# A change to a kernel

A Trainium2 kernel in raw Bass. Each change is traced through the code before it is run; then its result is given, and at the end why.

## The inputs

From the reference program:

~~~python
D_MODEL = 1024
BATCH = 1
SEQ = 256
DEPTH = 2
N_A = DEPTH // 2
N_B = DEPTH - N_A
N_DENSE = (DEPTH + 1) // 2
N_MOE = DEPTH // 2
MEM_LEN = 256
HEAD_DIM = 64
MEM_HEADS = 4
MEM_DIM = MEM_HEADS * HEAD_DIM
MIX_DIM = D_MODEL - MEM_DIM
GLA_HEADS = 4
GLA_DV = MIX_DIM // GLA_HEADS
GLA_DK = GLA_DV // 2
GLA_KDIM = GLA_HEADS * GLA_DK
GLA_GATE_RANK = 16
GLA_GATE_NORM = 16.0
GLA_CHUNK = 64
DIFF_HEADS = MIX_DIM // (2 * HEAD_DIM)
DIFF_VDIM = 2 * HEAD_DIM
Q_BLOCK = 128
ROPE_THETA = 10000.0
FFN_DENSE = 2816
N_EXPERTS = 8
TOP_K = 2
FFN_EXPERT = 3584
MOE_BLOCK = 256
EPS = 1e-6
A_SPLITS = (GLA_KDIM, 2 * GLA_KDIM, 2 * GLA_KDIM + MIX_DIM, 2 * GLA_KDIM + 2 * MIX_DIM,
            2 * GLA_KDIM + 2 * MIX_DIM + GLA_GATE_RANK)
W_IN_A = 2 * GLA_KDIM + 2 * MIX_DIM + GLA_GATE_RANK + MEM_DIM
W_IN_B = MIX_DIM + MEM_DIM
kernel_name = "yoco_gla_diffattn_moe_memory"
_drawn_inputs = setup_inputs
def setup_inputs(seed: int = 0) -> dict:
    key = jax.random.key(seed)
    ks = list(jax.random.split(key, 32))
    it = iter(ks)
    def normal(shape, scale):
        return jax.random.normal(next(it), shape, jnp.float32) * scale
    def w(shape, fan_in):
        return normal(shape, fan_in ** -0.5)
    def gain(shape):
        return 1.0 + normal(shape, 0.02)
    return {
        "x": normal((BATCH, SEQ, D_MODEL), 1.0),
        "mem": normal((BATCH, MEM_LEN, D_MODEL), 1.0),
        "g_mix": gain((DEPTH, D_MODEL)),
        "g_ffn": gain((DEPTH, D_MODEL)),
        "w_mem_kv": w((DEPTH, D_MODEL, 2 * MEM_DIM), D_MODEL),
        "w_out": w((DEPTH, D_MODEL, D_MODEL), D_MODEL),
        "w_in_a": w((N_A, D_MODEL, W_IN_A), D_MODEL),
        "w_gk_up": w((N_A, GLA_GATE_RANK, GLA_KDIM), GLA_GATE_RANK),
        "b_gk": normal((N_A, GLA_KDIM), 0.01),
        "g_gla": gain((N_A, GLA_DV)),
        "g_kv": gain((D_MODEL,)),
        "w_kv": w((D_MODEL, 2 * MIX_DIM), D_MODEL),
        "w_in_b": w((N_B, D_MODEL, W_IN_B), D_MODEL),
        "lambda_q1": normal((N_B, HEAD_DIM), 0.1),
        "lambda_k1": normal((N_B, HEAD_DIM), 0.1),
        "lambda_q2": normal((N_B, HEAD_DIM), 0.1),
        "lambda_k2": normal((N_B, HEAD_DIM), 0.1),
        "g_subln": gain((N_B, DIFF_VDIM)),
        "w_dense_gate": w((N_DENSE, D_MODEL, FFN_DENSE), D_MODEL),
        "w_dense_up": w((N_DENSE, D_MODEL, FFN_DENSE), D_MODEL),
        "w_dense_down": w((N_DENSE, FFN_DENSE, D_MODEL), FFN_DENSE),
        "w_router": w((N_MOE, D_MODEL, N_EXPERTS), D_MODEL),
        "w_exp_gate": w((N_MOE, N_EXPERTS, D_MODEL, FFN_EXPERT), D_MODEL),
        "w_exp_up": w((N_MOE, N_EXPERTS, D_MODEL, FFN_EXPERT), D_MODEL),
        "w_exp_down": w((N_MOE, N_EXPERTS, FFN_EXPERT, D_MODEL), FFN_EXPERT),
        "g_final": gain((D_MODEL,)),
    }
def setup_inputs(seed=0):
    import zlib
    import numpy as np
    out = dict(_drawn_inputs(seed))
    spreads = {}
    factors = {'b_gk': 8.0, 'g_kv': 3.203, 'g_subln': 2.723, 'g_final': 2.809}
    for name, (base, spread) in spreads.items():
        noise = np.random.default_rng([zlib.crc32(name.encode()), seed]).standard_normal(out[name].shape)
        drawn = base * np.exp(spread * noise) if base else spread * noise
        out[name] = __import__('jax').numpy.asarray(drawn.astype(out[name].dtype))
    for name, factor in factors.items():
        out[name] = (out[name] * factor).astype(out[name].dtype)
    return out
~~~

## The kernel

This version passes the check below. Parts that the changes do not touch are left out, as marked.

~~~python
import math
from contextlib import ExitStack
import concourse.bass as bass
from concourse import mybir
F32 = mybir.dt.float32
F32R = mybir.dt.float32r
U32 = mybir.dt.uint32
I32 = mybir.dt.int32
ALU = mybir.AluOpType
ACT = mybir.ActivationFunctionType
AX = mybir.AxisListType
P = 128
D = 1024
S = 256
KT = D // P
TT = S // P
# ... lines 17 to 22 left out
F_DENSE, F_EXP, NE = 2816, 3584, 8
# ... lines 24 to 30 left out
C_ID, C_IOTA, C_STRICT, C_CAUSAL, C_GLA, C_ROPE, C_EPS = 0, 128, 384, 512, 640, 704, 832
C_N = 833
def prefill_slots(w):
    slots, first = [], {}
    def add(stage, src, k0, kt, n0, n):
        first.setdefault(stage, len(slots))
        slots.append((src, k0, kt, n0, n))
# ... lines 38 to 44 left out
    for base in (768, 1536):
        add("in_a", w["w_in_a"][0], 0, 4, base, 512)
        add("in_a", w["w_in_a"][0], 4, 4, base, 512)
        add("in_a", w["w_in_a"][0], 0, 8, base + 512, 256)
# ... lines 49 to 53 left out
    n = F_DENSE // 256
    for i in range(n + 1):
        if i < n:
            add("dense", w["w_dense_gate"][0], 0, 8, 256 * i, 256)
            add("dense", w["w_dense_up"][0], 0, 8, 256 * i, 256)
        if i > 0:
            add("dense", w["w_dense_down"][0], 2 * (i - 1), 2, 0, D)
    blocks("in_b", w["w_in_b"][0], 2)
    blocks("kv", w["w_kv"], 3)
    for pair in (3, 0, 1, 2):
        add("out_b", w["w_out"][1], 2 * pair, 2, 0, D)
    add("router", w["w_router"][0], 0, 8, 0, NE)
    first["experts"] = len(slots)
    return slots, first
W_QMEM = 2 * GH * GDK + 2 * MIX + RANK
STEPS = F_EXP // 512
PER_EXPERT = 6 * STEPS
def trunk(nc, x, mem, g_mix, g_ffn, w_mem_kv, w_out, w_in_a, w_gk_up, b_gk, g_gla, g_kv, w_kv, w_in_b,
          lambda_q1, lambda_k1, lambda_q2, lambda_k2, g_subln, w_dense_gate, w_dense_up, w_dense_down,
          w_router, w_exp_gate, w_exp_up, w_exp_down, g_final, consts, out):
    W = dict(w_mem_kv=w_mem_kv, w_out=w_out, w_in_a=w_in_a, w_kv=w_kv, w_in_b=w_in_b,
             w_dense_gate=w_dense_gate, w_dense_up=w_dense_up, w_dense_down=w_dense_down, w_router=w_router)
    slots, first = prefill_slots(W)
    NPRE = first["experts"]
    routed_rows = nc.dram_tensor("routed_rows", ((NE + 1) * P, D), F32).ap()
    normed_rows = nc.dram_tensor("normed_rows", (S, D), F32).ap()
    with ExitStack() as ctx:
        def sb(name, shape, dt=F32):
            return ctx.enter_context(nc.sbuf_tensor(name, shape, dt))
        def sem(name):
            return ctx.enter_context(nc.semaphore(name))
# ... lines 85 to 93 left out
        act_hi = sb("act_hi", [P, KT, S], F32R)
        act_lo = sb("act_lo", [P, KT, S], F32R)
# ... lines 96 to 99 left out
        SCATTER_BANKS = (3, 7, 0, 7)
        ps = ctx.enter_context(nc.psum_tensor("ps", [P, 8, 512], F32))
        sb("split_pad", [P, 184])
        with ExitStack() as prefill:
# ... lines 104 to 107 left out
            T = sbp("T", [P, 8, D])
            v_tok = sbp("v_tok", [P, TT, MIX])
            kmT = sbp("kmT", [P, 2, 2, S])
            vm = sbp("vm", [P, 2, TT, MEM_DIM])
            qmT = sbp("qmT", [P, 2, S])
# ... lines 113 to 116 left out
            f_hi = sbp("f_hi", [P, 2, 2, S], F32R)
            f_lo = sbp("f_lo", [P, 2, 2, S], F32R)
# ... lines 119 to 121 left out
        ohT = sb("ohT", [P, S], F32R)
# ... lines 123 to 125 left out
        xg_hi, xg_lo = act_hi[:, :, 0:P], act_lo[:, :, 0:P]
        h_hi, h_lo = ([buf[:, 4 * i:4 * i + 4, P:S] for i in range(2)] for buf in (act_hi, act_lo))
        ident = cst[:, C_ID:C_ID + P]
# ... lines 129 to 147 left out
        f_gate, f_h = T[:, 0, 0:512], T[:, 1, 0:512]
# ... lines 149 to 162 left out
        logT = sc[0:NE, 2, 0:S]
# ... lines 164 to 174 left out
        h_ready = sem("h_ready")
        turned = sem("turned")
        turn_hi = sem("turn_hi")
        turn_lo = sem("turn_lo")
# ... lines 179 to 181 left out
        tile0_done = sem("tile0_done")
# ... lines 183 to 191 left out
        add_done = sem("add_done")
# ... lines 193 to 207 left out
        u_score = sem("u_score")
        u_max = sem("u_max")
        u_exp = sem("u_exp")
        u_prob = sem("u_prob")
        u_turned = sem("u_turned")
        u_pT = sem("u_pT")
        u_val = sem("u_val")
# ... lines 215 to 220 stand in the diff
        lam_a = sem("lam_a")
        logits_out = sem("logits_out")
        logits_turned = sem("logits_turned")
        top_d = sem("top_d")
        top_e = sem("top_e")
        chosen = sem("chosen")
        ranks = sem("ranks")
# ... lines 228 to 268 left out
        HALVES = (slice(0, 3), slice(3, 6))
        def unit_keys(u):
            kind, _, _, t = units[u]
            return S if kind == "mem" else P * (t + 1)
        def unit_scores_bank(u):
            if u < NU0:
                b = (2, 6)[u % 2]
                return ps[:, b:b + 2, 0:S]
# ... lines 277 to 281 left out
        def unit_query(u, i):
            kind, _, h, t = units[u]
            ts = slice(P * t, P * t + P)
            if u < NU0:
                return qmT[HEAD_DIM * i:HEAD_DIM * i + HEAD_DIM, h, ts]
            if kind == "mem":
                return qmT[:, h, ts] if i == 0 else qm_tok[:, t, P * h:P * h + P]
            return qT[:, h, ts] if i == 0 else q_raw[:, t, P * h:P * h + P]
        def unit_key(u, i):
            kind, l, h, _ = units[u]
            if u < NU0:
# ... lines 293 to 299 stand in the diff
                return ps[:, 2 * r, :], ps[:, 2 * r + 1, 0:256]
            return ps[:, 2 + r, :], None
        def heads_bank(part):
            two, one = ((0, 1), (2, 3))[part]
            return ps[:, two, :], ps[:, one, 0:S]
        block = ctx.enter_context(nc.Block())
        @block.sync
        def _(sp):
            with nc.allow_non_contiguous_dma(reason="the identity is a block of the constants"):
                sp.dma_start(ident, consts[:, C_ID:C_ID + P]).then_inc(ident_in, 16)
# ... lines 310 to 323 left out
            def expert_loads(sweep):
                base = NPRE + sweep * NE * PER_EXPERT
                with sp.Fori(0, NE) as e:
                    u = 0
                    for j in range(STEPS + 1):
                        for wgt in ((w_exp_gate, w_exp_up) if j < STEPS else ()):
                            for half in range(2):
                                s = base + u
# ... lines 332 to 343 left out
                        for half in (range(2) if j > 0 else ()):
                            s = base + u
# ... lines 346 to 353 left out
            over = sp.value_load(flag[0:1, 0:1], min_val=0, max_val=S)
# ... lines 355 to 364 left out
        def _(pool):
# ... lines 366 to 376 left out
            for n, used in zip(range(1, len(gains)), (2, 6, 8, 10, 12)):
# ... lines 378 to 382 left out
                pool.wait_ge(h_ready, used)
# ... lines 384 to 404 left out
        def _(act):
# ... lines 406 to 411 left out
            def split_to(end):
                for s in range(split[0], end):
                    kt, n = slot_shape(s)
                    act.wait_ge(raw_in[s % RAW], 16 * (s // RAW + 1))
                    if s >= SPLIT:
                        act.wait_ge(slot_used, s - SPLIT + 1)
                    nc.scalar.activation(w_hi[:, s % SPLIT, 0:kt * n], raw[:, s % RAW, 0:kt * n], ACT.Copy)\
                      .then_inc(hi_ready, 1)
                split[0] = max(split[0], end)
            turns = [0]
            def turn(tiles=range(TT)):
                n = turns[0]
                for t in tiles:
                    for half in range(2):
                        act.wait_ge(turned, 4 * n + 2 * t + half + 1)
                        nc.scalar.activation(
                            act_hi[:, 4 * half:4 * half + 4, P * t:P * t + P],
                            ps[:, turn_bank(n, t, half), :].rearrange("p (k n) -> p k n", k=4), ACT.Copy).then_inc(turn_hi, 1)
# ... lines 430 to 442 stand in the diff
                nc.scalar.activation(dst, src, func, scale=scale).then_inc(proj_out, 1)
            def unit_exp(u):
                nk = unit_keys(u)
                act.wait_ge(u_max, u + 1)
                for i in range(2):
                    c = 2 * (u % 3) + i
# ... lines 449 to 451 left out
            def unit_copy(u):
                n = 2 * S if units[u][0] == "mem" else unit_keys(u)
                act.wait_ge(u_turned, u + 1)
                nc.scalar.activation(pT[:, u % 2, 0:n], unit_turn_bank(u)[:, 0:n], ACT.Copy)\
                  .then_inc(u_pT, 1)
            def unit_square(u):
                kind, _, h, t = units[u]
                if kind == "diff":
                    act.wait_ge(u_out, u + 1)
                    hs = slice(DV * h, DV * h + DV)
                    nc.scalar.activation(diff_sq[:, t, hs], diff_o[:, t, hs], ACT.Square,
                                         accum_out=hss[:, DH * t + h:DH * t + h + 1]).then_inc(diff_sqs, 1)
            turn(range(0, 1))
            split_to(1)
            turn(range(1, TT))
# ... lines 467 to 469 left out
            norm(x_in, (16, 16))
# ... lines 471 to 474 left out
            turn()
            split_to(4 + 3)
            a = first["in_a"]
            act.wait_ge(one_row, 1)
            proj(a + 1, gd[0:RANK, 0:S], ps[0:RANK, 4, 0:S])
            proj(a + 2, qmT[:, :, :], ps[:, 5, :].rearrange("p (m s) -> p m s", m=2), scale=HEAD_DIM ** -0.5)
            act.wait_ge(gk_logit, 1)
            nc.scalar.activation(ge.rearrange("p (b n) -> p b n", b=2), ps[0:GDK, 6:8, :], ACT.Copy).then_inc(gk_act, 1)
# ... lines 483 to 490 left out
            def tile_out(done, n, dst, src, func=ACT.Copy):
# ... lines 492 to 534 left out
            nc.scalar.activation(hrms[:, 0:TT * GH], hss[:, 0:TT * GH], ACT.Sqrt, bias=eps, scale=1.0 / GDV)\
              .then_inc(gla_rms, 1)
            prime(ACT.Silu)
            split_to(a + 14)
            turn(range(0, 1))
            tile_out(slot_used, a + 11, H[:, 1, 0:512], ps[:, 6, :], ACT.Silu)
            tile_out(slot_used, a + 12, H[:, 1, 512:768], ps[:, 3, 0:256], ACT.Silu)
# ... lines 542 to 568 stand in the diff
                    act.wait_ge(block0_done, n)
                else:
                    act.wait_ge(slot_used, last_slot + 1)
                for dst, src in moves:
                    ins = nc.scalar.activation(dst, src, ACT.Copy, scale=scale)
                ins.then_inc(proj_out, 1)
            def rope_evacuate(r):
                t = r % 2
                ts = slice(P * t, P * t + P)
                four, two = rope_banks(r)
                act.wait_ge(rope_turned, r + 1)
                lower, upper = slice(0, HEAD_DIM), slice(HEAD_DIM, P)
                if r < 2:
                    qm = ps[:, 2 * r + 1, 256:512]
                    nc.scalar.activation(qmT[lower, :, ts], qm[lower].rearrange("p (m n) -> p m n", m=2), ACT.Copy)
                    nc.scalar.activation(qm_tok[upper, t, :], qm[upper], ACT.Copy)
                    nc.scalar.activation(qT[lower, 0:4, ts], four[lower].rearrange("p (m n) -> p m n", m=4), ACT.Copy)
                    nc.scalar.activation(q_raw[upper, t, 0:512], four[upper], ACT.Copy)
                    nc.scalar.activation(qT[lower, 4:6, ts], two[lower].rearrange("p (m n) -> p m n", m=2), ACT.Copy)
                    nc.scalar.activation(q_raw[upper, t, 512:768], two[upper], ACT.Copy).then_inc(rope_out, 1)
                elif r < 4:
                    nc.scalar.activation(kT[:, 0:4, ts], four.rearrange("p (m n) -> p m n", m=4), ACT.Copy)\
                      .then_inc(rope_out, 1)
                else:
# ... lines 593 to 601 stand in the diff
            evacuate(1, 0, b + 1, (q_raw[:, 0, 0:512], ps[:, 4, :]), scale=q_scale)
            split_to(b + 4)
            evacuate(1, 1, b + 1, (q_raw[:, 1, 0:512], ps[:, 5, :]), scale=q_scale)
            split_to(k + 1)
            evacuate(2, 0, b + 3, (q_raw[:, 0, 512:768], ps[:, 6, 0:256]), (qm_tok[:, 0, :], ps[:, 6, 256:512]),
                     scale=q_scale)
            turn(range(0, 1))
# ... lines 609 to 611 left out
            turn(range(1, TT))
# ... lines 613 to 649 left out
            nc.scalar.activation(act_hi[:, 6:8, :], ps[:, 7, :].rearrange("p (k n) -> p k n", k=2), ACT.Copy)\
# ... lines 651 to 665 left out
            def heads_high(part):
                two, one = heads_bank(part)
                act.wait_ge(heads_turned, part + 1)
                nc.scalar.activation(act_hi[:, 3 * part:3 * part + 2, :], two.rearrange("p (h n) -> p h n", h=2), ACT.Copy)
                nc.scalar.activation(act_hi[:, 3 * part + 2, :], one, ACT.Copy).then_inc(heads_hi, 1)
# ... lines 671 to 682 left out
            norm(add_done, (10, 12))
            turn()
# ... lines 685 to 687 left out
            def gathered(sweep, e):
                for half in range(2):
                    act.wait_ge(disp, sweep * 2 * NE + 2 * e + half + 1)
                    nc.scalar.activation(xg_hi[:, 4 * half:4 * half + 4, :],
                                         ps[:, 1 + 2 * half, :].rearrange("p (k n) -> p k n", k=4), ACT.Copy)\
                      .then_inc(xg_h, 1)
            def experts(sweep):
                done = sweep * NE
                base = NPRE + done * PER_EXPERT
                def evacuate_y(i):
                    act.wait_ge(slot_used, i * PER_EXPERT + base)
                    if sweep == 0:
                        act.wait_ge(routed, 1)
                    nc.scalar.activation(y_hi[:, 0:512], ps[:, 5, :], ACT.Copy).then_inc(e_yo, 1)
                    nc.scalar.activation(y_hi[:, 512:1024], ps[:, 6, :], ACT.Copy).then_inc(e_yo, 1)
                def split_slots(e, u0, n):
                    for s in range(base + u0, base + u0 + n):
                        act.wait_ge(raw_in[s % RAW], e * (16 * PER_EXPERT // RAW) + 16 * (s // RAW + 1))
                        act.wait_ge(slot_used, e * PER_EXPERT + s - E_SPLIT + 1)
                        nc.scalar.activation(e_whi[:, (s - NPRE) % E_SPLIT, :], raw[:, s % RAW, :], ACT.Copy)\
                          .then_inc(hi_ready, 1)
                def hidden(e, j):
                    act.wait_ge(e_tr, (e + done) * STEPS + j + 1)
                    nc.scalar.activation(h_hi[j % 2], ps[:, 4, :].rearrange("p (m n) -> p m n", m=4), ACT.Copy)\
                      .then_inc(e_hi, 1)
                def expert(e, last):
                    for j in range(STEPS):
# ... lines 715 to 720 left out
                        if j == 2:
                            act.wait_ge(oh_turned, e + done + 1)
                            nc.scalar.activation(ohT[:, :], ps[:, 7, 0:256], ACT.Copy).then_inc(ohT_ready, 1)
                        act.wait_ge(slot_used, e * PER_EXPERT + base + gate_end(j))
                        nc.scalar.activation(e_h[:, :], ps[:, j % 2, :], ACT.Silu).then_inc(e_silu, 1)
                        split_slots(e, gate_end(j + 1) - 2, 2)
                    if not last:
                        split_slots(e, PER_EXPERT, 1)
                    hidden(e, STEPS - 1)
                    if not last:
# ... lines 731 to 741 left out
            over = act.value_load(flag[0:1, 0:1], min_val=0, max_val=S)
# ... lines 743 to 746 left out
            norm(e_add, (4 * (NE + 1) - 2, 4 * (NE + 1)))
        @block.vector
        def _(dve):
# ... lines 750 to 755 left out
            def split_to(end):
                for s in range(split[0], end):
                    kt, n = slot_shape(s)
                    dve.wait_ge(hi_ready, s + 1)
                    nc.vector.tensor_tensor(w_lo[:, s % SPLIT, 0:kt * n], raw[:, s % RAW, 0:kt * n],
                                            w_hi[:, s % SPLIT, 0:kt * n].bitcast(F32), ALU.subtract)\
                      .then_inc(lo_ready, 1)
                split[0] = max(split[0], end)
            turns = [0]
            def turn(tiles=range(TT)):
                n = turns[0]
                for t in tiles:
                    for half in range(2):
                        dve.wait_ge(turn_hi, 4 * n + 2 * t + half + 1)
                        ks = slice(4 * half, 4 * half + 4)
                        nc.vector.tensor_tensor(
                            act_lo[:, ks, P * t:P * t + P], ps[:, turn_bank(n, t, half), :].rearrange("p (k n) -> p k n", k=4),
# ... lines 773 to 783 stand in the diff
                        dve.wait_ge(rms_ready, TT * (streams - 1) + t + 1)
                        link(nc.vector.reciprocal(rs[:, t:t + 1], rms[:, t:t + 1]))
                    nc.vector.scalar_tensor_tensor(out=H[:, t, :], in0=xres[:, t, :], scalar=rs[:, t:t + 1],
                                                   in1=gain[:, :], op0=ALU.mult, op1=ALU.mult).then_inc(signal, 1)
                norms[0] += 1
            def residual(t, half, bank):
                xs = xres[:, t, 512 * half:512 * half + 512]
                nc.vector.tensor_tensor(xs, xs, ps[:, bank, :], ALU.add).then_inc(add_done, 1)
# ... lines 792 to 824 left out
            nc.vector.memset(gd[0:2 * RANK, 0:S], 1.0).then_inc(one_row, 1)
# ... lines 826 to 828 left out
            turn(range(0, 1))
            split_to(1)
            turn(range(1, TT))
            split_to(2)
            norm(h_ready, 1)
            split_to(4 + 2)
            turn()
            split_to(4 + 3)
            a = first["in_a"]
# ... lines 838 to 885 left out
            def gla_scores(h):
# ... lines 887 to 889 left out
                for t in range(TT):
                    for c in range(2):
                        r = slice(CHUNK * c, CHUNK * c + CHUNK)
# ... lines 893 to 912 left out
            def gla_outputs(t):
# ... lines 914 to 918 left out
                ins.then_inc(h_ready, 1)
# ... lines 920 to 936 left out
            turn(range(0, 1))
# ... lines 938 to 940 left out
            turn(range(1, TT))
            split_to(first["dense"])
            dve.wait_ge(a_tile0, 4)
            residual(0, 0, 6)
            dve.wait_ge(slot_used, first["dense"] - 2)
            residual(1, 0, 7)
            split_to(first["dense"] + 1)
            def out_a_sums(t):
                if t == 0:
                    dve.wait_ge(tile0_done, 1)
# ... lines 951 to 960 stand in the diff
                if i < n_ff:
# ... lines 962 to 970 stand in the diff
                    if i > 0:
# ... lines 972 to 978 stand in the diff
                else:
# ... lines 980 to 989 stand in the diff
                dve.wait_ge(proj_out, evacuated)
                t = r % 2
                tiles, h0, h1 = ((slice(t, t + 1), 0, DH) if r < 2 else (slice(t, t + 1), 0, 4) if r < 4
                                 else (slice(0, TT), 4, DH))
                nt, nh = tiles.stop - tiles.start, 2 * (h1 - h0)
                v = src[:, tiles, P * h0:P * h1].rearrange("p t (h c d) -> p t h c d", h=nh, c=2)
# ... lines 996 to 1008 left out
            turn(range(0, 1))
            rope(q_raw, 0, N_IN_A + 3)
            split_to(k + 2)
            turn(range(1, TT))
# ... lines 1013 to 1044 left out
            for i in range(D0 + 3, U + 1):
# ... lines 1046 to 1049 left out
                if i == D0 + 4:
                    dve.wait_ge(mem_hi, 1)
                    nc.vector.tensor_tensor(act_lo[:, 6:8, :], ps[:, 7, :].rearrange("p (k n) -> p k n", k=2),
                                            act_hi[:, 6:8, :].bitcast(F32), ALU.subtract).then_inc(mem_lo, 1)
# ... lines 1054 to 1067 left out
            def heads_low(part):
                two, one = heads_bank(part)
                dve.wait_ge(heads_hi, part + 1)
                nc.vector.tensor_tensor(act_lo[:, 3 * part:3 * part + 2, :], two.rearrange("p (h n) -> p h n", h=2),
                                        act_hi[:, 3 * part:3 * part + 2, :].bitcast(F32), ALU.subtract)
                nc.vector.tensor_tensor(act_lo[:, 3 * part + 2, :], one, act_hi[:, 3 * part + 2, :].bitcast(F32),
# ... lines 1074 to 1082 left out
            def out_b_sums(t):
                if t == 0:
                    dve.wait_ge(tile0_done, 3)
# ... lines 1086 to 1089 left out
            norm(h_ready, 4, sums=out_b_sums)
            turn()
# ... lines 1092 to 1094 left out
            nc.vector.tensor_copy(logT, ps[0:NE, 4, 0:S]).then_inc(logits_out, 1)
# ... lines 1096 to 1134 left out
            def experts(sweep):
# ... lines 1136 to 1157 left out
                base = NPRE + done * PER_EXPERT
# ... lines 1159 to 1165 left out
                def split_slots(e, u0, n):
                    for s in range(base + u0, base + u0 + n):
# ... lines 1168 to 1171 left out
                def remainder_y(i):
                    for n in range(2):
                        ns = slice(512 * n, 512 * n + 512)
                        dve.wait_ge(e_yo, 2 * (i + sweep * (NE + 1)) + n + 1)
                        nc.vector.tensor_tensor(y_lo[:, ns], ps[:, 5 + n, :], y_hi[:, ns].bitcast(F32), ALU.subtract)\
# ... lines 1177 to 1183 left out
                def expert(e, last):
                    for j in range(STEPS):
# ... lines 1186 to 1202 left out
                        dve.wait_ge(slot_used, e * PER_EXPERT + base + gate_end(j) + 2)
# ... lines 1204 to 1233 left out
        def _(pe):
            def three(dst, l_hi, l_lo, r_hi, r_lo, start, stop):
                nc.tensor.matmul(dst, l_hi, r_hi, start=start, stop=False)
                nc.tensor.matmul(dst, l_lo, r_hi, start=False, stop=False)
                return nc.tensor.matmul(dst, l_hi, r_lo, start=False, stop=stop)
            used = [0]
            def take():
                s = used[0]
                used[0] += 1
                kt, n = slot_shape(s)
                pe.wait_ge(lo_ready, s + 1)
                return shaped(w_hi, s % SPLIT, kt, n), shaped(w_lo, s % SPLIT, kt, n)
            turns = [0]
            def turn(tiles=range(TT)):
                for t in tiles:
                    if turns[0] == 0:
                        pe.wait_ge(mem_in[t], 16)
                    else:
                        pe.wait_ge(h_ready, TT * (turns[0] - 1) + t + 1)
                    for half in range(2):
                        for k in range(4):
                            c = P * (4 * half + k)
                            ins = nc.tensor.transpose(ps[:, turn_bank(turns[0], t, half), P * k:P * k + P],
                                                      H[:, t, c:c + P], ident)
                        ins.then_inc(turned, 1)
                    turns[0] += t == TT - 1
            def await_turned(quarters):
                pe.wait_ge(turn_lo, 4 * (turns[0] - 1) + quarters)
            def feature_major(regions, width):
                hi, lo = take()
                for m, reg in enumerate(regions):
                    for k in range(KT):
                        if m == 0 and k % (KT // 2) == 0:
                            await_turned(3 if k == 0 else 4)
                        c = slice(width * m, width * m + width)
                        ins = three(reg, hi[:, k, c], lo[:, k, c], act_hi[:, k, :], act_lo[:, k, :], k == 0, k == KT - 1)
                return ins
            def mark(ins):
                ins.then_inc(slot_used, 1)
            def halves(b):
                return [ps[:, b, 0:256], ps[:, b, 256:512]]
            pe.wait_ge(ident_in, 16)
            turn()
            for l in range(2):
                mark(feature_major(halves(4 + 2 * l), P))
                hi, lo = take()
                for t in range(TT):
                    for k in range(KT):
                        ts = slice(P * t, P * t + P)
                        ins = three(halves(5 + 2 * l)[t], act_hi[:, k, ts], act_lo[:, k, ts], hi[:, k, :], lo[:, k, :],
                                    k == 0, k == KT - 1)
                mark(ins)
            turn()
            pe.wait_ge(proj_out, 4)
            mark(feature_major([ps[0:RANK, 4, 0:S]], RANK))
            mark(feature_major(halves(5), P))
            pe.wait_ge(proj_out, 5)
            pe.wait_ge(small_in, N_SMALL)
            for h in range(GH):
                ins = nc.tensor.matmul(ps[0:GDK, 6 + h // 2, S * (h % 2):S * (h % 2) + S],
                                       wgk[:, GDK * h:GDK * h + GDK], gd[0:RANK + 1, 0:S], start=True, stop=True)
            ins.then_inc(gk_logit, 1)
            def unit_scores(u):
# ... lines 1297 to 1301 left out
                for i in range(2):
                    ins = nc.tensor.matmul(scores[:, i, :], unit_query(u, i), unit_key(u, i), start=True, stop=not masked)
                    if masked:
                        ins = nc.tensor.matmul(scores[:, i, unit_keys(u) - P:unit_keys(u)], ident,
                                               cst[:, C_CAUSAL:C_CAUSAL + P], start=False, stop=True)
                ins.then_inc(u_score, 1)
            def unit_turn(u):
# ... lines 1309 to 1311 left out
                for k in range((2 * S if units[u][0] == "mem" else unit_keys(u)) // P):
                    ins = nc.tensor.transpose(unit_turn_bank(u)[:, P * k:P * k + P],
                                              sc[:, u % 3, P * k:P * k + P], ident)
                ins.then_inc(u_turned, 1)
            def unit_values(u):
# ... lines 1317 to 1321 left out
                if kind == "mem":
                    parts = [(vm[:, l], HEAD_DIM * (2 * h + i), HEAD_DIM, HEAD_DIM * i, S * i) for i in range(2)]
# ... lines 1324 to 1331 left out
            def half_block(held, bank, t, i, turn_no, first_tile=block0_done):
                if t == 0:
                    held.append(take())
                hi, lo = held[i]
                pe.wait_ge(turn_lo, 4 * turn_no + 2 * t + i + 1)
                ts = slice(P * t, P * t + P)
                for kk in range(KT // 2):
                    k = KT // 2 * i + kk
                    ins = three(ps[:, bank, :], act_hi[:, k, ts], act_lo[:, k, ts], hi[:, kk, :], lo[:, kk, :],
                                k == 0, k == KT - 1)
# ... lines 1342 to 1345 left out
            def narrow_block(held, reg, t):
                if t == 0:
                    held.append(take())
                hi, lo = held[0]
                ts = slice(P * t, P * t + P)
                for k in range(KT):
                    ins = three(reg, act_hi[:, k, ts], act_lo[:, k, ts], hi[:, k, :], lo[:, k, :], k == 0, k == KT - 1)
# ... lines 1353 to 1365 left out
            for i in range(4):
                if i >= 2:
                    pe.wait_ge(proj_out, 6 + i - 1)
                hi, lo = take()
                for m in range(2):
                    for k in range(KT):
                        c = slice(GDK * m, GDK * m + GDK)
                        ins = three(ps[0:GDK, i % 2, S * m:S * m + S], hi[:, k, c], lo[:, k, c], act_hi[:, k, :],
                                    act_lo[:, k, :], k == 0, k == KT - 1)
                    if m == 1:
                        mark(ins)
# ... lines 1377 to 1379 left out
            def gla_scores(h):
                hd = slice(S * h, S * h + S)
                if h >= 1:
                    pe.wait_ge(gla_sce, h)
                for n in range(NCH):
                    t, c = n // 2, n % 2
                    cs = slice(CHUNK * n, CHUNK * n + CHUNK)
                    nc.tensor.matmul(ps[CHUNK * c:CHUNK * c + CHUNK, 1, P * t + CHUNK * c:P * t + CHUNK * c + CHUNK],
                                     ki[:, hd][:, cs], qi[:, hd][:, cs], start=True, stop=True, skip_group_check=True)
                for t in range(TT):
                    ins = nc.tensor.transpose(ps[:, 1, 256 + GDK * t:256 + GDK * t + GDK],
                                              gk_[:, hd][:, P * t:P * t + P], ident[0:GDK, 0:GDK])
                ins.then_inc(gla_sc, 1)
            def gla_chunk_kv(h):
# ... lines 1394 to 1396 left out
                for n in range(NCH - 1):
                    t, r = n // 2, slice(CHUNK * (n % 2), CHUNK * (n % 2) + CHUNK)
# ... lines 1399 to 1402 left out
            def gla_outputs(h):
                pe.wait_ge(gla_st, h + 1)
                for t in range(TT):
# ... lines 1406 to 1408 left out
                    for c in range(2):
# ... lines 1410 to 1412 left out
                        q_st = gq[:, S * h + CHUNK * n:S * h + CHUNK * n + CHUNK]
# ... lines 1414 to 1416 left out
            x_turn, mix_turn = 1, 2
# ... lines 1418 to 1449 left out
            turn(range(0, 1))
            narrow_block(g2, ps[:, 3, 0:256], 1)
            pe.wait_ge(proj_out, 16)
            for i in range(2):
                half_block(o0, 6, 0, i, mix_turn, a_tile0)
            turn(range(1, TT))
            for i in range(2):
                half_block(o0, 7, 1, i, mix_turn, a_tile0)
# ... lines 1458 to 1487 stand in the diff
                pe.wait_ge(roped, r + 1)
                if r < 2:
                    for m in range(DH):
                        dst = four[:, P * m:P * m + P] if m < 4 else two[:, P * (m - 4):P * (m - 4) + P]
                        nc.tensor.transpose(dst, rot[:, t, P * m:P * m + P], ident)
                    for m in range(2):
                        ins = nc.tensor.transpose(ps[:, 2 * t + 1, 256 + P * m:256 + P * m + P],
                                                  qm_tok[:, t, P * m:P * m + P], ident)
                elif r < 4:
                    for m in range(4):
                        ins = nc.tensor.transpose(four[:, P * m:P * m + P], rot[:, t, P * m:P * m + P], ident)
                else:
                    for m in range(2):
                        for t in range(TT):
                            ins = nc.tensor.transpose(four[:, S * m + P * t:S * m + P * t + P],
                                                      rot[:, t, P * (4 + m):P * (4 + m) + P], ident)
# ... lines 1504 to 1506 left out
            turn(range(0, 1))
            pe.wait_ge(add_done, 6)
            for i in range(2):
                half_block(q0, 4, 0, i, mix)
            turn(range(1, TT))
            for i in range(2):
                half_block(q0, 5, 1, i, mix)
            pe.wait_ge(add_done, 8)
            for i in range(2):
                half_block(q1, 6, 0, i, mix)
            turn(range(0, 1))
            for i in range(2):
                half_block(q1, 7, 1, i, mix)
            turn(range(1, TT))
# ... lines 1521 to 1554 left out
            for m in range(2):
                for t in range(TT):
                    f = MIX + P * m
                    ins = nc.tensor.transpose(ps[:, 7, S * m + P * t:S * m + P * t + P], H[:, t, f:f + P], ident)
            ins.then_inc(mem_turned, 1)
            def out_product(k, t, w, kk):
                hi, lo = w
                for n in range(2):
                    ns = slice(512 * n, 512 * n + 512)
                    ts = slice(P * t, P * t + P)
                    ins = three(ps[:, ACC_BANK[t, n], :], act_hi[:, k, ts], act_lo[:, k, ts], hi[:, kk, ns],
                                lo[:, kk, ns], k == 6, k == 5)
# ... lines 1567 to 1572 left out
            def heads_turn(part):
                two, one = heads_bank(part)
                pe.wait_ge(heads_out, part + 1)
                for h in range(3):
                    for t in range(TT):
                        c = DV * (3 * part + h)
                        dst = two[:, S * h + P * t:S * h + P * t + P] if h < 2 else one[:, P * t:P * t + P]
                        ins = nc.tensor.transpose(dst, H[:, t, c:c + DV], ident)
                ins.then_inc(heads_turned, 1)
            U = len(units)
            for i in range(D0 + 4, U + 3):
# ... lines 1584 to 1592 left out
                if i == D0 + 6:
                    pe.wait_ge(mem_lo, 1)
                    w_mem = take()
# ... lines 1596 to 1598 left out
            w0, w1 = take(), take()
# ... lines 1600 to 1603 left out
            mark(ins)
# ... lines 1605 to 1607 left out
            w2 = take()
            pe.wait_ge(heads_lo, 2)
            for t in range(TT):
                ins = out_product(3, t, w1, 1)
                if t == TT - 1:
                    mark(ins)
                for k in range(4, 6):
                    ins = out_product(k, t, w2, k - 4)
                if t == 0:
                    ins.then_inc(tile0_done, 1)
            mark(ins)
            turn()
            pe.wait_ge(add_done, 12)
            mark(feature_major([ps[0:NE, 4, 0:S]], NE))
            pe.wait_ge(logits_out, 1)
            for t in range(TT):
                ins = nc.tensor.transpose(ps[:, 5, NE * t:NE * t + NE], logT[:, P * t:P * t + P], ident[0:NE, 0:NE])
# ... lines 1625 to 1641 left out
            def experts(sweep):
                done = sweep * NE
                base = NPRE + done * PER_EXPERT
# ... lines 1645 to 1652 left out
                def scatter(i, t):
                    for n in range(2):
# ... lines 1655 to 1658 left out
                        dst, sel, ns = ps[:, SCATTER_BANKS[2 * t + n], :], ohT[:, P * t:P * t + P], slice(512 * n, 512 * n + 512)
                        nc.tensor.matmul(dst, sel, y_hi[:, ns], start=True, stop=False)
                        nc.tensor.matmul(dst, sel, y_lo[:, ns], start=False, stop=True).then_inc(e_comb, 1)
                def slot(e, u, kt, n):
                    pe.wait_ge(lo_ready, e * PER_EXPERT + base + u + 1)
                    return shaped(e_whi, u % E_SPLIT, kt, n), shaped(e_wlo, u % E_SPLIT, kt, n)
                def product(e, u0, bank):
                    for half in range(2):
                        hi, lo = slot(e, u0 + half, 4, 512)
                        for kk in range(4):
                            k = 4 * half + kk
                            ins = three(bank, xg_hi[:, k, :], xg_lo[:, k, :], hi[:, kk, :], lo[:, kk, :],
                                        k == 0, k == KT - 1)
# ... lines 1672 to 1684 left out
                def down(e, j, u0, parts=range(2)):
                    pe.wait_ge(e_lo, (e + done) * STEPS + j + 1)
                    for half in parts:
                        hi, lo = slot(e, u0 + half, 2, D)
                        for m in range(2):
                            f = 2 * half + m
                            for n in range(2):
                                ns = slice(512 * n, 512 * n + 512)
# ... lines 1693 to 1743 left out
    half = HEAD_DIM // 2
# ... lines 1745 to 1752 left out
def kernel(**inputs):
# ... lines 1754 to 1759 left out
    for name in _INS:
        a = _np.ascontiguousarray(inputs[name])
        arrays[f"in_{name}_dram"] = a
        args.append(nc.dram_tensor(f"in_{name}_dram", a.shape, _mybir.dt.from_np(a.dtype), kind="ExternalInput").ap())
    c = constants(_np)
    arrays["in_consts_dram"] = c
    args.append(nc.dram_tensor("in_consts_dram", c.shape, F32, kind="ExternalInput").ap())
    args.append(nc.dram_tensor("out_0_dram", (1, S, D), F32, kind="ExternalOutput").ap())
# ... lines 1768 to 1770 left out
~~~

## The check

Each version is built for the chip and then run in the instruction-level simulator with its race detector on. The run must end, and the outputs must be finite and agree with the reference within bounds. A version can fail by a data race, a semaphore race, a deadlock, NaN or inf, wrong values, a read of memory that it has not written, or a refusal by the build. The simulator fills memory that was never written with NaN and refuses most reads of bytes that still belong to an earlier tile. The race detector takes semaphore waits and drains, with what follows from them, as order. Queue order serves between TensorE's matmuls and transposes, except in the row-tile case below; on another engine it does not order a compute instruction's write after an earlier compute instruction's read, whatever the distance. It also counts as data races, when nothing orders them, two engines on one PSUM bank and 32-partition quadrant, reads included; two matmuls from different row tiles of one tiling mode into one bank and quadrant; and two Pool instructions in which different Q7 cores both read or both write the same 16 partitions, the cores being counted from each operand's start partition. A wait on an engine's compute instruction covers its earlier compute instructions. Most reads of SBUF or PSUM bytes last written under another tensor's name are refused, padding included.

## Change 1, to the kernel above

~~~diff
--- before.py
+++ after.py
@@ -215,6 +215,7 @@
         u_out = sem("u_out")
         ff_silu = sem("ff_silu")
         ff_h = sem("ff_h")
+        f_turned = sem("f_turned")
         ff_hi = sem("ff_hi")
         ff_lo = sem("ff_lo")
         lam_v = sem("lam_v")
@@ -293,7 +294,7 @@
                 return kmT[HEAD_DIM * i:HEAD_DIM * i + HEAD_DIM, l, h, :]
             return kmT[:, l, h, :] if kind == "mem" else kT[:, h, 0:unit_keys(u)]
         def turn_bank(n, t, half):
-            return (0, 7, 2, 3)[2 * t + half] if n == 2 else 2 * t + half
+            return {2: (0, 7, 2, 3), 3: (1, 3, 4, 5)}.get(n, (0, 1, 2, 3))[2 * t + half]
         GLA_OUT = (4, 5, 1, 2)
         def rope_banks(r):
             if r < 2:
@@ -430,13 +431,15 @@
                     turns[0] += t == TT - 1
             def prime(func):
                 nc.scalar.activation(primed, ones[0:1, 0:1], func)
-            def norm(ready, counts):
+            def norm(ready, counts, tile0=None):
                 prime(ACT.Sqrt)
                 for t in range(TT):
                     act.wait_ge(ready, counts[t])
                     link(nc.scalar.activation(H[:, t, :], xres[:, t, :], ACT.Square, accum_out=ss[:, t:t + 1]))
                     nc.scalar.activation(rms[:, t:t + 1], ss[:, t:t + 1], ACT.Sqrt, bias=eps, scale=1.0 / D)\
                       .then_inc(rms_ready, 1)
+                    if t == 0 and tile0 is not None:
+                        tile0()
             def proj(after, dst, src, func=ACT.Copy, ahead=3, scale=1.0):
                 split_to(after + ahead)
                 act.wait_ge(slot_used, after)
@@ -542,27 +545,33 @@
             split_to(a + 15)
             turn(range(1, TT))
             split_to(first["dense"] + 1)
-            norm(add_done, (3, 4))
-            turn()
-            split_to(first["dense"] + 3)
+            d = first["dense"]
+            def dense_tile0():
+                split_to(d + 2)
+                turn(range(0, 1))
+            norm(add_done, (3, 4), tile0=dense_tile0)
             prime(ACT.Silu)
-            d = first["dense"]
+            turn(range(1, TT))
+            split_to(d + 3)
             n_ff = F_DENSE // 256
             for i in range(n_ff + 1):
                 base = d + 3 * i - (1 if i > 0 else 0)
                 if i < n_ff:
                     split_to(base + 2)
                 if i > 0:
-                    act.wait_ge(ff_h, i)
+                    if i == 1:
+                        act.wait_ge(f_turned, 1)
+                    else:
+                        act.wait_ge(ff_h, i)
                     if i > 2:
                         act.wait_ge(slot_used, base - 3)
-                    nc.scalar.activation(f_hi[:, (i - 1) % 2, :, :], f_h.rearrange("p (m s) -> p m s", m=2), ACT.Copy)\
-                      .then_inc(ff_hi, 1)
+                    nc.scalar.activation(f_hi[:, (i - 1) % 2, :, :], (ps[:, 0, :] if i == 1 else f_h)
+                                         .rearrange("p (m s) -> p m s", m=2), ACT.Copy).then_inc(ff_hi, 1)
                 if i < n_ff:
                     act.wait_ge(slot_used, base + 1)
                     nc.scalar.activation(f_gate, ps[:, i % 2, :], ACT.Silu).then_inc(ff_silu, 1)
                 if i > 0:
-                    split_to(base + (3 if i < n_ff else 1))
+                    split_to(base + (3 if i < n_ff - 1 else 4 if i < n_ff else 2))
             b, k, o = first["in_b"], first["kv"], first["out_b"]
             def evacuate(n, t, last_slot, *moves, scale=1.0):
                 if t == 0:
@@ -593,9 +602,10 @@
                     nc.scalar.activation(kT[:, 4:6, :], four.rearrange("p (m n) -> p m n", m=2), ACT.Copy)\
                       .then_inc(rope_out, 1)
             act.wait_ge(zeros_out, 16 * (NE + 1))
-            split_to(b + 2)
-            norm(add_done, (6, 8))
-            turn(range(0, 1))
+            def mix_tile0():
+                split_to(b + 2)
+                turn(range(0, 1))
+            norm(add_done, (6, 8), tile0=mix_tile0)
             split_to(b + 3)
             turn(range(1, TT))
             q_scale = HEAD_DIM ** -0.5
@@ -773,11 +783,13 @@
                             act_hi[:, ks, P * t:P * t + P].bitcast(F32), ALU.subtract).then_inc(turn_lo, 1)
                     turns[0] += t == TT - 1
             norms = [0]
-            def norm(signal, streams, new=True, sums=None):
+            def norm(signal, streams, new=True, sums=None, tile0=None):
                 n = norms[0]
                 for t in range(TT):
                     if sums is not None:
                         sums(t)
+                    if t == 1 and tile0 is not None:
+                        tile0()
                     if t == 0:
                         dve.wait_ge(gain_in, 16 * (n + 1))
                     if new:
@@ -951,10 +963,13 @@
                 else:
                     dve.wait_ge(slot_used, first["dense"])
                 residual(t, 1, 4 + t)
-            norm(h_ready, 2, sums=out_a_sums)
-            turn()
-            split_to(first["dense"] + 3)
             d = first["dense"]
+            def dense_tile0():
+                turn(range(0, 1))
+                split_to(d + 2)
+            norm(h_ready, 2, sums=out_a_sums, tile0=dense_tile0)
+            turn(range(1, TT))
+            split_to(d + 3)
             n_ff = F_DENSE // 256
             for i in range(n_ff + 1):
                 base = d + 3 * i - (1 if i > 0 else 0)
@@ -962,9 +977,10 @@
                     split_to(base + 2)
                 if i > 0:
                     dve.wait_ge(ff_hi, i)
-                    nc.vector.tensor_tensor(f_lo[:, (i - 1) % 2, :, :], f_h.rearrange("p (m s) -> p m s", m=2),
+                    nc.vector.tensor_tensor(f_lo[:, (i - 1) % 2, :, :], (ps[:, 0, :] if i == 1 else f_h)
+                                            .rearrange("p (m s) -> p m s", m=2),
                                             f_hi[:, (i - 1) % 2, :, :].bitcast(F32), ALU.subtract).then_inc(ff_lo, 1)
-                    split_to(base + (3 if i < n_ff else 1))
+                    split_to(base + (3 if i < n_ff - 1 else 4 if i < n_ff else 2))
                 if i < n_ff:
                     dve.wait_ge(ff_silu, i + 1)
                     dve.wait_ge(slot_used, base + 2)
@@ -972,7 +988,6 @@
                         dve.wait_ge(ff_lo, i)
                     nc.vector.tensor_tensor(f_h, f_gate, ps[:, 2 + i % 2, :], ALU.mult).then_inc(ff_h, 1)
             b, k, o = first["in_b"], first["kv"], first["out_b"]
-            split_to(b + 2)
             def dense_sums(t):
                 if t == 0:
                     dve.wait_ge(tile0_done, 2)
@@ -980,10 +995,12 @@
                     dve.wait_ge(slot_used, b)
                 for half in range(2):
                     residual(t, half, 4 + 2 * t + half)
-            norm(h_ready, 3, sums=dense_sums)
-            turn(range(0, 1))
+            def mix_tile0():
+                turn(range(0, 1))
+                split_to(b + 2)
+            norm(h_ready, 3, sums=dense_sums, tile0=mix_tile0)
+            turn(range(1, TT))
             split_to(b + 3)
-            turn(range(1, TT))
             norm(h_ready, 3, new=False)
             split_to(k + 1)
             def rope(src, r, evacuated):
@@ -1458,30 +1475,66 @@
             for t in range(TT):
                 for i in range(2):
                     half_block(o1, 4 + t, t, i, mix_turn, tile0_done)
-            turn()
-            pe.wait_ge(add_done, 4)
             n_ff = F_DENSE // 256
-            for i in range(n_ff + 1):
-                if i < n_ff:
-                    if i >= 2:
-                        pe.wait_ge(ff_silu, i - 1)
-                        pe.wait_ge(ff_h, i - 1)
+            def first_pair():
+                pair = []
+                for t in range(TT):
+                    if t == 0:
+                        turn(range(0, 1))
+                    ts = slice(P * t, P * t + P)
                     for j in range(2):
-                        mark(feature_major(halves(2 * j + i % 2), P))
-                if i > 0:
+                        if t == 0:
+                            pair.append(take())
+                        hi, lo = pair[j]
+                        for k in range(KT):
+                            if j == 0 and k % (KT // 2) == 0:
+                                pe.wait_ge(turn_lo, 4 * (mix_turn + 1) + 2 * t + 1 + k // (KT // 2))
+                            if t == 0 and j == 1 and k == KT // 2:
+                                turn(range(1, TT))
+                            ins = three(halves(2 * j)[t], act_hi[:, k, ts], act_lo[:, k, ts], hi[:, k, :], lo[:, k, :],
+                                        k == 0, k == KT - 1)
+                        if t == TT - 1:
+                            mark(ins)
+            def turn_first_hidden():
+                pe.wait_ge(ff_silu, 1)
+                pe.wait_ge(ff_h, 1)
+                for m in range(2):
+                    for t in range(TT):
+                        ins = nc.tensor.transpose(ps[:, 0, S * m + P * t:S * m + P * t + P],
+                                                  f_h[:, S * t + P * m:S * t + P * m + P], ident)
+                ins.then_inc(f_turned, 1)
+            def dense_down(i, t, held):
+                hi, lo = held
+                c, ts = i % 2, slice(P * t, P * t + P)
+                for m in range(2):
+                    for n in range(2):
+                        ns = slice(512 * n, 512 * n + 512)
+                        ins = three(ps[:, 4 + 2 * t + n, :], f_hi[:, c, m, ts], f_lo[:, c, m, ts],
+                                    hi[:, m, ns], lo[:, m, ns], i == 0 and m == 0, i == n_ff - 1 and m == 1)
+                return ins
+            first_pair()
+            for i in range(1, n_ff):
+                if i >= 2:
+                    pe.wait_ge(ff_silu, i - 1)
+                    pe.wait_ge(ff_h, i - 1)
+                for j in range(2):
+                    mark(feature_major(halves(2 * j + i % 2), P))
+                    if i == 1 and j == 0:
+                        turn_first_hidden()
+                if i < n_ff - 1:
                     pe.wait_ge(ff_lo, i)
-                    hi, lo = take()
-                    c = (i - 1) % 2
+                    held = take()
                     for t in range(TT):
-                        ts = slice(P * t, P * t + P)
-                        for m in range(2):
-                            for n in range(2):
-                                ns = slice(512 * n, 512 * n + 512)
-                                ins = three(ps[:, 4 + 2 * t + n, :], f_hi[:, c, m, ts], f_lo[:, c, m, ts],
-                                            hi[:, m, ns], lo[:, m, ns], i == 1 and m == 0, i == n_ff and m == 1)
-                        if i == n_ff and t == 0:
-                            ins.then_inc(tile0_done, 1)
+                        ins = dense_down(i - 1, t, held)
                     mark(ins)
+            pe.wait_ge(ff_lo, n_ff - 1)
+            last = [take()]
+            dense_down(n_ff - 2, 0, last[0])
+            pe.wait_ge(ff_lo, n_ff)
+            last.append(take())
+            dense_down(n_ff - 1, 0, last[1]).then_inc(tile0_done, 1)
+            mark(dense_down(n_ff - 2, 1, last[0]))
+            mark(dense_down(n_ff - 1, 1, last[1]))
             def rope_turn(r):
                 t = r % 2
                 four, two = rope_banks(r)
~~~

### Trace

1. Hunks in order.
   - New semaphore `f_turned`.
   - `turn_bank`: turn 3 now uses banks 1, 3, 4, 5.
   - ACT `norm`: optional `tile0` callback after tile 0's Sqrt.
   - ACT dense: split and turn of tile 0 move into the norm; trip 1 waits on `f_turned` and reads bank 0; trips 10 and 11 split one slot further.
   - ACT in_b: same callback.
   - DVE `norm`: callback after `sums(1)`; dense and in_b norms use it; `f_lo` of trip 1 reads bank 0; the `split_to(b + 2)` after the loop goes.
   - PE: `first_pair`, `turn_first_hidden`, `dense_down`, a new tail; `pe.wait_ge(add_done, 4)` removed.

2. Turn 3 banks. Tile 0 goes to banks 1 and 3, after `h_ready` 5. Bank 3 last held mix turn tile 1 half 1, and PE's o1 `half_block` waited `turn_lo` 4*2+2+1+1 = 12, so both readers finished. Bank 1's earlier GLA readers lie in left-out lines, but the old map also put tile 0 half 1 in bank 1 behind the same wait. Tile 1 goes to banks 4 and 5, which held the o1 products. DVE reads them in `residual(t, 1, 4 + t)`, both before the signal of `h_ready` 6, for which the transposes wait. Closed.

3. Does the removed `add_done` 4 leave banks 4 to 7 open for the first down product? `h_ready` 6 follows `residual(1, 1, 5)`, the fourth increment. `first_pair` at t=1, k=4 waits `turn_lo` 12+2+1+1 = 16, so the transposes in 4 and 5 are read too. Banks 6 and 7 were read by the earlier residuals. The removed wait is implied.

4. Deadlock around the dense norm. ACT tile 0: `add_done` 3, rms, split of slot d+1, then `turned` 14. DVE: `residual(0,...)`, rms 0, `h_ready` 5, then `sums(1)` waits `slot_used` d and gives `add_done` 4, and only then `tile0()` waits `turn_hi` 13 and 14 and `hi_ready` d+2. PE finishes o1 without either callback, then turns tile 0. ACT goes on to `add_done` 4, already given, and rms 1; DVE gives `h_ready` 6. PE needs it only at t=0, j=1, k=4, after taking slots d and d+1, whose remainders come before rms 1 on DVE. No cycle.

5. `first_pair` arithmetic. lhsT is `act_hi[:, k, ts]`, K=128 and M=128 tokens; rhs is 256 features; the output is `halves(2*j)[t]`, columns 256t of bank 0 or 2. Does the `start` of t=1 in bank 0 destroy t=0? By the Trainium skill's PSUM page it clears bits, not data, and the t=0 group is complete. The tile 1 transposes inside the open bank 2 group write banks 4 and 5 only. Marks: j=0 gives `slot_used` d+1, j=1 gives d+2, each on the last matmul at t=1.
   Meanwhile ACT writes tile 1 columns of `act_hi` while PE reads tile 0 columns; disjoint. PE waits `turn_lo` 13, 14 then 15, 16.

6. Layout of the first hidden. `f_h` column S*t + feature. The transpose takes `f_h[:, S*t + P*m : +P]` to column S*m + P*t of bank 0: features on partitions, tokens along the row, which is what the `(m s)` view of `f_hi` wants. F32 input, identity and output all agree. Both halves m and both t are written, 512 columns, before any read.

7. Bank 0 hazards. Transposes wait `ff_silu` 1 (ACT's read) and `ff_h` 1. ACT copies after `f_turned` 1; DVE subtracts after `ff_hi` 1; PE's next write of bank 0 is gate 2, after the i=1 wait `ff_lo` 1. Between these, PE writes bank 3 and ACT's Silu reads bank 1. No shared bank.
   `f_gate`: the trip 1 Silu overwrites what DVE read for `f_h`. ACT no longer waits `ff_h` 1 directly, but `f_turned` comes from a PE instruction after PE's `ff_h` 1 wait, so the order is transitive.
   `f_h`: DVE's second write follows `ff_hi` 1, hence follows PE's transposes.

8. Could trip 1 lock up? PE gate 1 uses slot d+2, ready by `split_to(d + 3)` on both engines. ACT at i=0 needs `slot_used` d+1, at i=1 splits d+3 and then waits `f_turned`. PE needs only `ff_silu` 1 and `ff_h` 1; DVE gives `ff_h` 1 after `slot_used` d+2. Progress. Up 1 takes slot d+3, which DVE splits before waiting `ff_hi` 1.

9. Middle trip, i=5: base d+14; PE takes gate d+14, up d+15, down 4 at d+16, the list's order. Waits `ff_silu` 4 and `ff_h` 4 free banks 1 and 3. ACT's `slot_used` base-3 = d+11 means down 2 (slot d+10) is done with `f_hi[0]`. Correct.

10. Tail. i=10: slots d+29 and d+30 are marked, count d+31. Down 9 is d+31, down 10 is d+32. ACT's `split_to(base + 4)` reaches slot d+32 and needs `slot_used` d+33-SPLIT. The value of SPLIT is left out; PE reaches d+31 without any more from ACT beyond this trip's earlier work, so SPLIT of 2 or more serves, and the in_b block, holding b and b+1 while b+2 is split before `turn(range(1, TT))`, already relies on 3. DVE splits d+32 before `f_h` of trip 10; up 10 needs only lo of d+30, already made. No cycle.
    At i=11, ACT writes `f_hi[0]` after `slot_used` d+29, which is down 8 marked; down 9 lives in `f_hi[1]`, so both halves coexist. Then b is split, after `ff_hi` 11; PE can finish on `ff_lo` 11.
    PE does down 9 and 10 for tile 0, banks 4 and 5, with stop at i=10, m=1, then `tile0_done` 2. DVE reads 4 and 5 while PE writes 6 and 7. Marks give d+32 and d+33 = b, one per slot; start is only at i=0, m=0.

11. In_b norm. DVE: `add_done` 5, 6, `h_ready` 7, then `slot_used` b, `add_done` 7, 8, turn of tile 0, slot b+1, rms, `h_ready` 8. ACT splits b+1, turns tile 0, waits `add_done` 8. PE turns tile 0, waits `add_done` 6, takes b and b+1, then waits `h_ready` 8. DVE turns tile 1 before the `new=False` norm rewrites H. Turn 4 falls to default banks 0 to 3, read before `h_ready` 7. No circular wait.

12. Weighing: no fault was met. The riskiest new access is the transposed hidden in bank 0, with ACT's overwrite of `f_gate` behind `f_turned`; `pe.wait_ge(ff_h, 1)` before the transposes and the `ff_lo` 1 wait before gate 2 close it. The only remaining doubt is the left-out SPLIT and loader lines. The forecast is a pass.

Verdict before the run: it passes the check (chance of passing: 88 in 100).

### Result

The version passed the check.

## Why change 1 passed

A near version deadlocked:

~~~text
DeadlockException: Deadlock detected!
simulate(): machine quiescent with 46 timeline(s) still parked — deadlock:
  core 0 I-1044: parked on SemWait { wait: SyncWait { sync_type: semaphore, id: 119, ant_name: Some("turned"), wait_mode: sem_ge_imm, wait_value: Some(15), wait_reg: None }, receive_overhead_ns: 8 }
  core 0 I-107: parked on SemWait { wait: SyncWait { sync_type: semaphore, id: 116, ant_name: Some("lo_ready"), wait_mode: sem_ge_imm, wait_value: Some(22), wait_reg: None }, receive_overhead_ns: 0 }
[cut]
~~~

From that version to this one (the hunks that bear on the fault; 8 others are left out):

~~~diff
--- before.py
+++ after.py
@@ -545,9 +546,12 @@
             turn(range(1, TT))
             split_to(first["dense"] + 1)
-            norm(add_done, (3, 4), tile0=lambda: turn(range(0, 1)))
+            d = first["dense"]
+            def dense_tile0():
+                split_to(d + 2)
+                turn(range(0, 1))
+            norm(add_done, (3, 4), tile0=dense_tile0)
+            prime(ACT.Silu)
             turn(range(1, TT))
-            split_to(first["dense"] + 3)
-            prime(ACT.Silu)
-            d = first["dense"]
+            split_to(d + 3)
             n_ff = F_DENSE // 256
             for i in range(n_ff + 1):
@@ -955,8 +964,11 @@
                     dve.wait_ge(slot_used, first["dense"])
                 residual(t, 1, 4 + t)
-            norm(h_ready, 2, sums=out_a_sums, tile0=lambda: turn(range(0, 1)))
+            d = first["dense"]
+            def dense_tile0():
+                turn(range(0, 1))
+                split_to(d + 2)
+            norm(h_ready, 2, sums=out_a_sums, tile0=dense_tile0)
             turn(range(1, TT))
-            split_to(first["dense"] + 3)
-            d = first["dense"]
+            split_to(d + 3)
             n_ff = F_DENSE // 256
             for i in range(n_ff + 1):
@@ -1465,5 +1480,6 @@
                 pair = []
                 for t in range(TT):
-                    turn(range(t, t + 1))
+                    if t == 0:
+                        turn(range(0, 1))
                     ts = slice(P * t, P * t + P)
                     for j in range(2):
@@ -1471,13 +1487,21 @@
                             pair.append(take())
                         hi, lo = pair[j]
-                        for m in range(2):
-                            c = slice(P * m, P * m + P)
-                            for k in range(KT):
-                                if j == 0 and m == 0 and k % (KT // 2) == 0:
-                                    pe.wait_ge(turn_lo, 4 * (mix_turn + 1) + 2 * t + 1 + k // (KT // 2))
-                                ins = three(halves(2 * j)[m][:, ts], hi[:, k, c], lo[:, k, c], act_hi[:, k, ts],
-                                            act_lo[:, k, ts], k == 0, k == KT - 1)
+                        for k in range(KT):
+                            if j == 0 and k % (KT // 2) == 0:
+                                pe.wait_ge(turn_lo, 4 * (mix_turn + 1) + 2 * t + 1 + k // (KT // 2))
+                            if t == 0 and j == 1 and k == KT // 2:
+                                turn(range(1, TT))
+                            ins = three(halves(2 * j)[t], act_hi[:, k, ts], act_lo[:, k, ts], hi[:, k, :], lo[:, k, :],
+                                        k == 0, k == KT - 1)
                         if t == TT - 1:
                             mark(ins)
+            def turn_first_hidden():
+                pe.wait_ge(ff_silu, 1)
+                pe.wait_ge(ff_h, 1)
+                for m in range(2):
+                    for t in range(TT):
+                        ins = nc.tensor.transpose(ps[:, 0, S * m + P * t:S * m + P * t + P],
+                                                  f_h[:, S * t + P * m:S * t + P * m + P], ident)
+                ins.then_inc(f_turned, 1)
             def dense_down(i, t, held):
                 hi, lo = held
~~~

The change could most easily have broken at slot `d+1` of the dense block. PE's `first_pair` takes slots `d` and `d+1` for token tile 0 and only then runs `turn(range(1, TT))`. Slot `d+1` must therefore be split before ACT or DVE blocks on tile 1's turn. `dense_tile0` guarantees this: `split_to(d + 2)` stands inside the norm callback on both engines. The `turn(range(1, TT))` calls follow it.

The near version had only `split_to(first["dense"] + 1)` before its tile 1 turn, and `split_to(first["dense"] + 3)` after it. Its PE turned tile 1 with `turn(range(t, t + 1))`, after both `take()` calls of t=0. The message fits. ACT's wait on `turned` 15 is 4*3+2*1+0+1, tile 1's first half. `lo_ready` 22 is slot 21. That is `d+1` if `d` is 20, which is likely since part of the slot list is left out. PE waits for the remainder of `d+1`, ACT for PE's tile 1 turn, and DVE can subtract only after ACT's high part.

The deciding rule comes from the code: an engine blocked in its program order cannot reach a later split. The message shows ACT's parked wait and one on `lo_ready` 22, the count that PE's take of slot `d+1` needs.

The trace in hindsight. Step 4 decided it. It lists "split of slot d+1" before the tile 1 work on ACT, and says of slots d and d+1 that their "remainders come before rms 1 on DVE". That is the order the near version lacked. Recounted: `turned` 13 and 14 for tile 0, `h_ready` 5 and 6, base d+14 at i=5, slots d+31 and d+32 for the last two down products, b = d+33. Step 12 names the bank 0 transposes as riskiest; their waits do close, though the near run broke at step 4's place. Step 10 rested on the left-out value of SPLIT, inferring at least 3, and step 2 on left-out bank 1 readers. The pass settles both for the simulator; a chip run is not run.

To carry over. When an engine's token-tile turn is interleaved with matmuls that take several weight slots, check that every slot PE takes before the next turn is split on ACT and DVE before either waits for that turn.
